# A change to a kernel

A Trainium2 kernel in raw Bass for eight cores. Each change is traced through the code before it is run; then its result is given, and at the end why.

## The inputs

From the reference program:

~~~python
D_MODEL = 2048
BATCH = 2
SEQ = 8192
DEPTH = 1
D_CONV = D_MODEL // 2
CONV_K = 31
D_SGU = D_MODEL // 2
SGU_GROUPS = 8
SGU_HEAD = D_SGU // SGU_GROUPS
CHUNK = 128
D_FF = 5632
FFN_K = 3
N_MOD = 6
D_IN = 2 * D_CONV + 2 * D_SGU + 2 * D_MODEL
EPS = 1e-6
def setup_inputs(seed: int = 0) -> dict:
    key = jax.random.key(seed)
    ks = jax.random.split(key, 24)
    L, D = DEPTH, D_MODEL
    n = lambda k, shape, s: jax.random.normal(k, shape, jnp.float32) * s
    return {
        "x": n(ks[0], (BATCH, SEQ, D), 1.0),
        "c": n(ks[1], (BATCH, D), 1.0),
        "w_ada": n(ks[2], (L, D, N_MOD * D), 0.5 * D ** -0.5),
        "b_ada": n(ks[3], (L, N_MOD * D), 0.01),
        "norm1_g": 1.0 + n(ks[4], (L, D), 0.02),
        "w_in": n(ks[5], (L, D, D_IN), D ** -0.5),
        "b_in": n(ks[6], (L, D_IN), 0.01),
        "conv_dw_w": n(ks[7], (L, CONV_K, D_CONV), CONV_K ** -0.5),
        "conv_dw_b": n(ks[8], (L, D_CONV), 0.01),
        "conv_ln_g": 1.0 + n(ks[9], (L, D_CONV), 0.02),
        "conv_ln_b": n(ks[10], (L, D_CONV), 0.01),
        "w_conv_out": n(ks[11], (L, D_CONV, D), D_CONV ** -0.5),
        "sgu_ln_g": 1.0 + n(ks[12], (L, D_SGU), 0.02),
        "sgu_ln_b": n(ks[13], (L, D_SGU), 0.01),
        "w_spatial": n(ks[14], (L, SGU_GROUPS, CHUNK, CHUNK), CHUNK ** -0.5),
        "b_spatial": 1.0 + n(ks[15], (L, SGU_GROUPS, CHUNK), 0.01),
        "w_sgu_out": n(ks[16], (L, D_SGU, D), D_SGU ** -0.5),
        "w_out": n(ks[17], (L, D, D), D ** -0.5),
        "norm2_g": 1.0 + n(ks[18], (L, D), 0.02),
        "w_up": n(ks[19], (L, D, 2 * D_FF), D ** -0.5),
        "ffn_dw_w": n(ks[20], (L, FFN_K, 2 * D_FF), FFN_K ** -0.5),
        "ffn_dw_b": n(ks[21], (L, 2 * D_FF), 0.01),
        "w_down": n(ks[22], (L, D_FF, D), D_FF ** -0.5),
        "final_g": 1.0 + n(ks[23], (D,), 0.02),
    }
~~~

## The kernel

This version passes the check below. Parts that the changes do not touch are left out, as marked.

~~~python
import numpy as np
from contextlib import ExitStack
import concourse.bass as bass
import concourse.mybir as mybir
from concourse.bass_utils import run_bass_kernel_spmd
F32 = mybir.dt.float32
BF16 = mybir.dt.bfloat16
AF = mybir.ActivationFunctionType
ALU = mybir.AluOpType
D = 2048
KC = 16
DC = 1024
CC = 8
CONV_K = 31
HALO = CONV_K - 1
EPS = 1e-6
NCORES = 8
SLOT_E = 2048
# ... lines 19 to 25 stand in the diff
    o = 0
    for name, n in items:
        off[name] = (o, n)
# ... lines 29 to 34 left out
        self.glu0, self.A = glu0, width - glu0
        self.own, self.lead = own, self.M - own
# ... lines 37 to 43 left out
        self.Q = self.M // 4
        self.nrm = ((0, width // 2), (width // 2, width // 2))
        self.uls = ((0, ulens[0]), (ulens[0], ulens[1]))
        self.fin = ((0, self.half), (self.half, self.half))
        self.h2 = 2 - self.lead
        self.q0 = 8 - (skip - glu0) // 4
class Cfg:
    def __init__(self):
# ... lines 52 to 54 left out
        self.st = (Stretch(0, 768, 124, 92, 640, (388, 256)), Stretch(768, 768, 0, 0, 768, (384, 384)),
                   Stretch(1536, 640, 0, 0, 640, (384, 256)))
        self.NTOK = 2176
# ... lines 58 to 64 stand in the diff
        self.head_u = 5
CFG = Cfg()
class Ring:
# ... lines 68 to 70 left out
        self.at = {}
    def put(self, key, freed):
        b = self.i
        self.at[key] = (b, self.freed[b])
        self.freed[b] = freed
        self.i = (b + 1) % self.n
# ... lines 77 to 84 left out
    def did(self, name, *key, by=1):
        self.n[name] = self.n.get(name, 0) + by
        self.seen[(name,) + key] = self.n[name]
        return self.sem(name), by
    def ev(self, name, *key):
        if self.known and (name,) + key not in self.known:
            raise KeyError((name,) + key)
        return self.sem(name), self.known.get((name,) + key, 1)
# ... lines 93 to 96 left out
def up_order(cfg, hh):
    n = cfg.head_u if hh == 0 else 0
    lo = hh * cfg.HK
    return ([(lo + i, s) for s in range(2) for i in range(n)]
            + [(lo + i, s) for i in range(n, cfg.HK) for s in range(2)])
ADA_N1 = tuple(b for q in range(8) for b in (8 + q, q))
ADA_GLU = {1: (16,), 3: (17,), 5: (18,), 7: (19,)}
ADA_V = {0: (20,), 1: (21,)}
ADA_U = {g: (22 + g,) for g in range(8)}
# ... lines 106 to 112 stand in the diff
NRM2_B = {0: (0, 1, 2, 3, 4, 5), 1: (6, 7, 8, 9, 10), 2: (11, 12, 13, 14, 15)}
def plan_buffers(cfg):
    bank, tmp, dt, xb = Ring(8), Ring(cfg.ntmp), Ring(cfg.ndt), Ring(cfg.nxs)
    def ada(t, blocks):
        if t == 0:
            for b in blocks:
                bank.put(("ada", b), ("mod", b))
# ... lines 120 to 131 left out
    for t in range(n_st):
        for j in range(CC):
            for s in range(2):
                bank.put(("gat", t, j, s), ("sig", t, j, s))
                bank.put(("val", t, j, s), ("glu", t, j, s))
                tmp.put(("sg", t, j, s), ("glu", t, j, s))
            if t > 0 and j == 0:
                stats(t - 1, 2)
            if t == 0 and j == 0:
# ... lines 141 to 153 stand in the diff
        for g in range(CC):
# ... lines 155 to 161 stand in the diff
                        dt.put(("t2", t, i, s), ("ub", t, i, s))
            ada(t, ADA_U.get(g, ()))
        for j in range(KC):
            for s in range(2):
                bank.put(("gb", t, j, s), ("sb", t, j, s))
# ... lines 167 to 207 left out
def _build(cfg, known):
    FC, HK, TM, NTOK, NOUT = cfg.FC, cfg.HK, cfg.TM, cfg.NTOK, cfg.NOUT
    ST = cfg.st
    NST = len(ST)
# ... lines 212 to 233 left out
    with ExitStack() as st:
        def sb(name, shape, dt):
            return st.enter_context(nc.sbuf_tensor(name, list(shape), dt))
        T_ = Tally(nc, st, known)
        did, ev = T_.did, T_.ev
        X = sb("X", [128, KC * TM], F32)
        x = X[:, :].rearrange("p (k t) -> p k t", t=TM)
# ... lines 241 to 256 stand in the diff
        bfull = G[:, AWW + 4096:AWW + 5120]
        wsp = G[:, 0:1024]
        bsp = G[:, 1024:2048]
        maskT = G[:, 2048:2176]
        sq2 = G[:, HK * TM // 2 - KC * TM // 2:].bitcast(BF16).rearrange("p (k t) -> p k t", t=TM)
        h = sb("h", [128, KC, TM + 2], BF16)
        S_ = sb("S", [128, KC * TM], BF16)
        S = S_[:, :].rearrange("p (k t) -> p k t", t=TM)
        ac16 = S_[:, 0:CC * TM].rearrange("p (g q) -> p g q", q=TQ)
        acsq = S_[:, CC * TM:].rearrange("p (g q) -> p g q", q=TQ)
        a2p = ac16
        acc = S_[:, 0:2 * TM].bitcast(F32)
# ... lines 269 to 278 stand in the diff
        xs = [sb(f"xs{i}", [128, 386], F32) for i in range(cfg.nxs)]
        rstd = sb("rstd", [128, TM], F32)
        mean = sb("mean", [128, TQ], F32)
        vecs = sb("vecs_s", [128, NV], F32)
        dv = sb("dv", [128, 96 + 2 * KC], F32)
        wsb = sb("wsb", [128, CC, 128], BF16)
        onesD = sb("onesD", [128, 128], BF16)
        onesP = sb("onesP", [128, 4, 32], BF16)
        ones1 = sb("ones1", [128, 128], BF16)
# ... lines 288 to 294 stand in the diff
        banks = [st.enter_context(nc.psum_tensor(f"bank{i}", [128, 512], F32)) for i in range(8)]
        def V(name, j):
            o, _ = voff[name]
            return vecs[:, o + j:o + j + 1]
# ... lines 299 to 302 left out
        def bk(*key):
            return banks[BANK[key][0]]
        def tm(*key):
            return tmps[TMP[key][0]]
# ... lines 307 to 313 left out
        o_cdw = voff["cdw4"][0]
# ... lines 315 to 327 left out
            def ada(t, blocks):
                if t == 0:
                    for b in blocks:
                        load(w_ada_d[2 * b], ("ada", b))
                        load(w_ada_d[2 * b + 1], ("ada", b))
# ... lines 333 to 368 left out
        def _(sp):
            def xload(key, k, c0, n):
                i, freed = XS[key]
                if freed:
                    sp.wait_ge(*ev(*freed))
                sp.dma_start(out=xs[i][:, 0:n], in_=xd[:, k, c0:c0 + n]).then_inc(*did(f"xs{i}", *key, by=16))
            sp.dma_start(out=vecs[:], in_=vecs_d).then_inc(*did("c_vecs", by=16))
            for q in range(4):
                sp.dma_start(out=x[:, 4 * q:4 * q + 4, :], in_=xd[:, 4 * q:4 * q + 4, 0:TM]).then_inc(
                    *did(f"xin{q}", by=16))
            sp.dma_start(out=maskT, in_=mask_d).then_inc(*did("c_mask", by=16))
            sp.dma_start(out=wsp, in_=wsp_d).then_inc(*did("c_wsp", by=16))
            sp.dma_start(out=bsp, in_=bsp_d).then_inc(*did("c_bsp", by=16))
# ... lines 382 to 387 stand in the diff
                for j0 in (0, 4):
                    sp.wait_ge(*ev("a2p", t, 4 * j0 + 15))
                    for r in range(4):
                        for f in range(4):
                            sp.dma_start(out=a2[32 * r:32 * r + 32, j0:j0 + 4, f, 0:Q],
                                         in_=by_r[32 * f:32 * f + 32, r, j0:j0 + 4, 0:Q]).then_inc(
                                *did("a2", t, by=16))
            for t, s_ in enumerate(ST):
                if t > 0:
                    sp.wait_ge(*ev("dmm", t - 1, 1, KC - 1, 1))
                    sp.wait_ge(*ev("bfull_out"))
                    sp.dma_start(out=bvbc, in_=bvbc_d).then_inc(*did("bvbc", t, by=16))
                    sp.dma_start(out=bfull, in_=bfull_d).then_inc(*did("bfin", t, by=16))
                    p = ST[t - 1]
                    for q in FIN_ORDER:
                        sp.wait_ge(*ev("fin", t - 1, 4 * q + 3))
# ... lines 404 to 409 stand in the diff
                        sp.wait_ge(*ev("vn", t, s_.chunks - 1))
                    sp.dma_start(out=x[:, 4 * q:4 * q + 4, 0:s_.M],
                                 in_=xd[:, 4 * q:4 * q + 4, s_.h0 + s_.m0:s_.h0 + s_.W]).then_inc(
                        *did(f"xres{q}", t, by=16))
# ... lines 414 to 432 left out
        def _(pe):
# ... lines 434 to 440 left out
            def bank(*key):
                b, freed = BANK[key]
                if freed:
                    pe.wait_ge(*ev(*freed))
                return banks[b]
            def mm(psap, pairs):
                n = len(pairs)
                for i, (l, r) in enumerate(pairs):
                    ins = pe.matmul(psap, lhsT=l, rhs=r, start=(i == 0), stop=(i == n - 1))
                return ins
            def ada(t, blocks):
                if t == 0:
                    for b in blocks:
                        b_ = bank("ada", b)
                        for c in range(2):
                            wv = w128(slot())
                            ins = mm(b_[:, c:c + 1], [(wv[:, k, :], csb[:, k:k + 1]) for k in range(KC)])
                        ins.then_inc(*did("ada", b))
            def stats(t, which, src, cols, squared, halves=(0, 1), nk=KC):
                for s in halves:
                    c0, n = cols[s]
                    b_ = bank("ms", t, which, s)
# ... lines 463 to 465 left out
            def mixed(t, s_, g):
                for s, (c0, n) in enumerate(s_.uls):
                    b_ = bank("smm", t, g, s)
                    if g == 0 and s == 0:
                        pe.wait_ge(*ev("vn", t, s_.chunks - 1))
                    at = 0
                    first = 0 if s_.lead else -1
                    if s == 0 and s_.lead:
                        mm(b_[:, 0:4], [(vn[:, 0, g * 128:(g + 1) * 128], wsb[:, g, 124:128])])
                        at = 4
                    for i in range((n - at) // 128):
                        ch = first + 1 + (3 * s) + i
                        ins = mm(b_[:, at:at + 128], [(vn[:, ch, g * 128:(g + 1) * 128], wsb[:, g, :])])
                        at += 128
                    ins.then_inc(*did("smm", t, g, s))
# ... lines 481 to 484 left out
            for t, s_ in enumerate(ST):
                for j in range(CC):
                    wg, wv = w128(slot()), w128(slot())
                    c = slice(0, 128)
                    for s, (c0, n) in enumerate(s_.glus):
                        lo = s_.glu0 + c0
                        b_ = bank("gat", t, j, s)
# ... lines 492 to 495 left out
                        b_ = bank("val", t, j, s)
                        mm(b_[:, :n], [(wv[:, k, c], h[:, k, lo:lo + n]) for k in range(KC)]).then_inc(
# ... lines 498 to 500 left out
                    if t == 0 and j == 0:
                        pe.wait_ge(*ev("ones1"))
                        for half in range(2):
                            b_ = bank("wsum", half)
                            pe.wait_ge(*ev("wsb", half * 4 + 3))
                            for gg in range(4):
                                g = half * 4 + gg
                                ins = mm(b_[:, gg * 128:(gg + 1) * 128], [(ones1[:], wsb[:, g, :])])
# ... lines 509 to 529 stand in the diff
                        for bb in range(2):
                            ins = mm(b_[:, bb * 256:(bb + 1) * 256],
# ... lines 532 to 538 stand in the diff
                            pe.wait_ge(*ev("acc", t, CC - 1))
                            mm(b_[:, :Q], [(lnw, ac16[:, i, 0:Q]) for i in range(NG)]).then_inc(*did("lnm", t))
                            b_ = bank("lnq", t)
                            pe.wait_ge(*ev("acq", t, CC - 1))
                            mm(b_[:, :Q], [(lnw, acsq[:, i, 0:Q]) for i in range(NG)]).then_inc(*did("lnq", t))
                    ada(t, ADA_V[vh])
                for g in range(CC):
                    wu = w128(slot())
                    c = slice(0, 128)
                    for s, (c0, n) in enumerate(s_.uls):
# ... lines 549 to 557 stand in the diff
                    wgb, wga = w128(slot()), w128(slot())
                    wcs = slot()[:, :].rearrange("p (h k c) -> p h k c", h=2, c=128)
                    c = slice(0, 128)
                    for s, (c0, n) in enumerate(s_.mix):
                        lo = s_.m0 + c0
                        mm(bank("gb", t, j, s)[:, :n], [(wgb[:, k, c], h[:, k, lo:lo + n]) for k in range(KC)]
# ... lines 564 to 566 left out
                        b_ = bank("yb", t, j, s)
                        if j == 0 and s == 0:
                            pe.wait_ge(*ev("ub", t, CC - 1, 1))
                        mm(b_[:, :n], [(wcs[:, 1, k, c], ub[:, k, c0:c0 + n]) for k in range(CC)]).then_inc(
                            *did("yb", t, j, s))
                        b_ = bank("ya", t, j, s)
# ... lines 573 to 579 left out
                for i, (j, s) in enumerate(order):
# ... lines 581 to 585 left out
                    b_ = bank("omm", t, j, s)
                    for k in range(KC):
                        if i in (0, 2):
                            pe.wait_ge(*ev("mrg", t, k, s))
                        ins = pe.matmul(b_[:, :n], lhsT=wo[j][:, k, :], rhs=S[:, k, c0:c0 + n],
# ... lines 591 to 593 left out
                for hh in range(2):
# ... lines 595 to 598 left out
                    for i, (jf, s) in enumerate(up_order(cfg, hh)):
# ... lines 600 to 602 left out
                        lo, n = s * s_.half, s_.half + 2
                        for half, name in ((1, "upg"), (0, "upv")):
                            b_ = bank(name, t, jf, s)
# ... lines 606 to 618 left out
                    for j in range(KC):
                        wd = w128(slot()), w128(slot())
                        for s, (c0, n) in enumerate(s_.fin):
# ... lines 622 to 624 left out
                            for kk in range(HK):
                                if j == 0 and kk == HK - 1:
                                    pe.wait_ge(*ev("g", t, hh * HK + HK - 1, s))
                                ins = pe.matmul(b_[:, :n], lhsT=wd[2 * kk // HK][:, kk % (HK // 2), :], rhs=gbuf[:, kk, c0:c0 + n],
# ... lines 629 to 632 left out
        def _(act):
# ... lines 634 to 661 left out
            for t, s_ in enumerate(ST):
                for j in range(CC):
                    for s, (c0, n) in enumerate(s_.glus):
                        sg = tmp("sg", t, j, s)
                        act.wait_ge(*ev("gat", t, j, s))
                        act.activation(out=sg[:, :n], in_=bk("gat", t, j, s)[:, :n], func=AF.Sigmoid,
                                       bias=V("b_agate", j), scale=1.0).then_inc(*did("sig", t, j, s))
                    if t > 0 and j == 0:
                        act.wait_ge(*ev("nt", t, 0, KC - 1, 1))
                        for s, (c0, n) in enumerate(ST[t - 1].fin):
# ... lines 672 to 682 stand in the diff
                    act.activation(out=acsq[:, 4 * j:4 * j + 4, 0:Q], in_=acb[:, 4 * j:4 * j + 4, 0:Q],
                                   func=AF.Square).then_inc(*did("acq", t, j))
                act.wait_ge(*ev("lnm", t))
                act.activation(out=mean[:, 0:Q], in_=bk("lnm", t)[:, :Q], func=AF.Identity).then_inc(
                    *did("mean", t))
                act.wait_ge(*ev("var", t))
                act.activation(out=rstd[:, 0:Q], in_=rstd[:, 0:Q], func=AF.Sqrt, bias=epsT[:],
                               scale=1.0).then_inc(*did("lstd", t))
                for j in range(CC):
                    act.wait_ge(*ev("lt", t, j))
                    for i in range(4 * j, 4 * j + 4):
                        act.activation(out=a2p[:, i, 0:Q], in_=acb[:, i, 0:Q], func=AF.Silu, bias=V("clb4", i),
# ... lines 695 to 701 stand in the diff
                               scale=1.0).then_inc(*did("vstd", t))
                for g in range(CC):
                    for s, (c0, n) in enumerate(s_.uls):
                        gu = tmp("gu", t, g, s)
                        act.wait_ge(*ev("umm", t, g, s))
                        act.activation(out=gu[:, :n], in_=bk("umm", t, g, s)[:, :n], func=AF.Gelu,
                                       bias=V("b_u", g), scale=1.0).then_inc(*did("ug", t, g, s))
                for j in range(KC):
                    for s, (c0, n) in enumerate(s_.mix):
                        sb_ = tmp("sb", t, j, s)
                        act.wait_ge(*ev("gb", t, j, s))
                        act.activation(out=sb_[:, :n], in_=bk("gb", t, j, s)[:, :n], func=AF.Sigmoid,
                                       bias=V("b_gb", j), scale=1.0).then_inc(*did("sb", t, j, s))
# ... lines 715 to 773 left out
        def _(dve):
            def dtmp(*key):
                i, freed = DT[key]
                if freed:
                    dve.wait_ge(*ev(*freed))
                return dts[i]
# ... lines 780 to 783 left out
            def scaled(t, which, k, s, src, g0, c0, n):
                d = dtmp("nt", t, which, k, s)
                dve.scalar_tensor_tensor(out=d[:, :n], in0=src, scalar=MOD(g0 + k),
                                         in1=rstd[:, c0:c0 + n], op0=ALU.mult, op1=ALU.mult).then_inc(
                    *did("nt", t, which, k, s))
            def ada(t, blocks):
                if t == 0:
                    for b in blocks:
                        dve.wait_ge(*ev("ada", b))
                        dve.tensor_tensor(out=dv[:, 2 * b:2 * b + 2], in0=bk("ada", b)[:, 0:2],
# ... lines 794 to 806 stand in the diff
                    dve.tensor_tensor(out=acc[:, c0:c0 + n], in0=S[:, sqk(0), c0:c0 + n], in1=S[:, sqk(1), c0:c0 + n],
                                      op=ALU.add).then_inc(*did("acc_", t, which, k, c0))
                elif k > 1:
                    dve.wait_ge(*ev("acc_", t, which, k - 1, c0))
                    dve.tensor_tensor(out=acc[:, c0:c0 + n], in0=acc[:, c0:c0 + n], in1=S[:, sqk(k), c0:c0 + n],
                                      op=ALU.add).then_inc(*did("acc_", t, which, k, c0))
            def split(t, which, n, last):
                dve.wait_ge(*ev("acc_", t, which, KC - 1, last))
                dve.tensor_copy(out=parts[:, 0, 0:n], in_=acc[:, 0:n]).then_inc(*did("hi", t, which))
                dve.wait_ge(*ev("hi", t, which))
                dve.tensor_tensor(out=parts[:, 1, 0:n], in0=acc[:, 0:n], in1=parts[:, 0, 0:n],
                                  op=ALU.subtract).then_inc(*did("parts", t, which))
# ... lines 819 to 844 left out
            for g in range(CC):
                dve.tensor_tensor(out=wsb[:, g, :], in0=wsp[:, g * 128:(g + 1) * 128], in1=maskT,
                                  op=ALU.mult).then_inc(*did("wsb", g))
            dve.wait_ge(*ev("wsb", CC - 1))
            for t, s_ in enumerate(ST):
                nT = s_.chunks
# ... lines 851 to 858 stand in the diff
                    squares(t - 1, 2, KC - 1, 0, p.M, ("sq", t - 1, 2, KC - 1))
                    split(t - 1, 2, p.M, 0)
                for j in range(CC):
# ... lines 862 to 870 stand in the diff
                        if t > 0 and j > 0:
                            for _ in range(4):
                                if n_fin < KC:
                                    final(t - 1, 4 * FIN_ORDER[n_fin // 4] + n_fin % 4)
                                    n_fin += 1
                    if t == 0 and j == 0:
                        dve.wait_ge(*ev("c_bsp"))
                        for half in range(2):
                            dve.wait_ge(*ev("wsum", half))
                            for gg in range(4):
                                g = half * 4 + gg
                                ins = dve.scalar_tensor_tensor(
                                    out=bfull[:, g * 128:(g + 1) * 128], in0=bk("wsum", half)[:, gg * 128:(gg + 1) * 128],
                                    scalar=V("slb", g), in1=bsp[:, g * 128:(g + 1) * 128], op0=ALU.mult, op1=ALU.add)
                            ins.then_inc(*did("bfull", half))
                        dve.wait_ge(*ev("bfull", 1))
                    if t > 0 and j == 0:
                        for s, (c0, n) in enumerate(ST[t - 1].fin):
# ... lines 889 to 895 stand in the diff
                    for i in (DG_GLU if t > 0 else DG_GLU0).get(j, ()):
# ... lines 897 to 925 stand in the diff
                                *did("msq", t))
                            dve.wait_ge(*ev("msq", t))
                            dve.wait_ge(*ev("lnq", t))
                            dve.tensor_tensor(out=r, in0=bk("lnq", t)[:, :Q], in1=r, op=ALU.subtract).then_inc(
                                *did("var", t))
# ... lines 931 to 937 stand in the diff
                                                  in1=mean[:, 0:Q].unsqueeze(1).broadcast_to([128, 4, Q])).then_inc(
                                    *did("ls", t, j))
                                dve.wait_ge(*ev("ls", t, j))
# ... lines 941 to 956 stand in the diff
                dve.wait_ge(*ev("vstd", t))
# ... lines 958 to 964 stand in the diff
                for g in range(CC):
                    for s, (c0, n) in enumerate(s_.uls):
                        d = dtmp("t2", t, g, s)
                        b_ = bk("smm", t, g, s)
                        dve.wait_ge(*ev("smm", t, g, s))
                        at = 0
                        bf = bfull[:, g * 128:(g + 1) * 128]
                        if s == 0 and s_.lead:
                            dve.scalar_tensor_tensor(out=d[:, 0:4], in0=b_[:, 0:4], scalar=V("slg", g),
                                                     in1=bf[:, 124:128], op0=ALU.mult, op1=ALU.add)
                            at = 4
                        q = (n - at) // 128
                        dve.scalar_tensor_tensor(
                            out=d[:, at:n].rearrange("p (q c) -> p q c", c=128),
                            in0=b_[:, at:n].rearrange("p (q c) -> p q c", c=128), scalar=V("slg", g),
                            in1=bf.unsqueeze(1).broadcast_to([128, q, 128]), op0=ALU.mult, op1=ALU.add).then_inc(
                            *did("t2", t, g, s))
                        dve.wait_ge(*ev("t2", t, g, s))
                        dve.wait_ge(*ev("ug", t, g, s))
                        dve.tensor_tensor(out=ub[:, g, c0:c0 + n], in0=d[:, :n], in1=tm("gu", t, g, s)[:, :n],
                                          op=ALU.mult).then_inc(*did("ub", t, g, s))
                    ada(t, ADA_U.get(g, ()))
                for j in range(KC):
                    for s, (c0, n) in enumerate(s_.mix):
                        sa, sb_ = tm("sa", t, j, s), tm("sb", t, j, s)
                        dve.wait_ge(*ev("sb", t, j, s))
                        dve.wait_ge(*ev("yb", t, j, s))
                        dve.tensor_tensor(out=sb_[:, :n], in0=sb_[:, :n], in1=bk("yb", t, j, s)[:, :n],
                                          op=ALU.mult).then_inc(*did("myb", t, j, s))
# ... lines 994 to 996 left out
                        dve.tensor_tensor(out=by4, in0=by4, in1=bk("ya", t, j, s)[:, :n].rearrange(
                            "p (f q) -> p q f", f=4), op=ALU.mult).then_inc(*did("mya", t, j, s))
                        dve.wait_ge(*ev("mya", t, j, s))
                        dve.tensor_tensor(out=S[:, j, c0:c0 + n], in0=sa[:, :n], in1=sb_[:, :n],
                                          op=ALU.add).then_inc(*did("mrg", t, j, s))
# ... lines 1002 to 1028 left out
                    dve.tensor_scalar(out=h[:, :, 0:2], in0=h[:, :, 0:2], scalar1=V("flag", 0), scalar2=None,
                                      op0=ALU.mult).then_inc(*did("hlead", t))
                for hh in range(2):
                    for i, (jf, s) in enumerate(up_order(cfg, hh)):
# ... lines 1033 to 1035 left out
                        for half, name, o in ((1, "upg", "og"), (0, "upv", "ov")):
                            o_, b_ = tm(o, t, jf, s)[:, :n], bk(name, t, jf, s)
# ... lines 1038 to 1098 left out
def prep_shared(cfg, inp):
    FC, HK, DFF = cfg.FC, cfg.HK, cfg.DFF
# ... lines 1101 to 1121 left out
    sh["eye4"] = np.ascontiguousarray(np.tile(np.eye(32, dtype=np.float32), (4, 1)))
    sh["ones_p"] = np.ascontiguousarray(np.kron(np.eye(4, dtype=np.float32), np.full((32, 32), 1.0 / DC, np.float32)))
    voff, NV = vec_layout(cfg)
    vecs = np.zeros((128, NV), np.float32)
    def put(name, arr):
        o, n = voff[name]
        assert arr.shape == (128, n), (name, arr.shape, n)
        vecs[:, o:o + n] = arr
# ... lines 1130 to 1132 left out
    put("b_aval", _fm(b_in[0:1024], CC))
    put("b_agate", _fm(b_in[1024:2048], CC))
    put("b_u", _fm(b_in[2048:3072], CC))
# ... lines 1136 to 1145 stand in the diff
    put("clb4", by32(inp["conv_ln_b"]))
    put("slg", _fm(f(inp["sgu_ln_g"])[0], CC))
    put("slb", _fm(f(inp["sgu_ln_b"])[0], CC))
    put("fdw", np.ascontiguousarray(f(inp["ffn_dw_w"])[0].reshape(3, 2 * FC, 128).transpose(2, 1, 0)).reshape(128, 2 * FC * 3))
# ... lines 1150 to 1153 left out
def make_in_maps(cfg, inp):
    x = np.asarray(inp["x"], np.float32)
    c = np.asarray(inp["c"], np.float32)
    B, S, _ = x.shape
# ... lines 1158 to 1162 left out
    for core in range(NCORES):
# ... lines 1164 to 1170 left out
        vecs = sh["vecs"].copy()
# ... lines 1172 to 1180 left out
def kernel(**inp):
    cfg = CFG
    x = np.asarray(inp["x"], np.float32)
    B, S, _ = x.shape
# ... lines 1185 to 1197 left out
~~~

## The check

Each version is built for the chip and then run in the instruction-level simulator with its race detector on. The run must end, and the outputs must be finite and agree with the reference within bounds. A version can fail by a data race, a semaphore race, a deadlock, NaN or inf, wrong values, a read of memory that it has not written, or a refusal by the build. The simulator fills memory that was never written with NaN and refuses most reads of bytes that still belong to an earlier tile. The race detector takes semaphore waits and drains, with what follows from them, as order. Queue order serves between TensorE's matmuls and transposes, except in the row-tile case below; on another engine it does not order a compute instruction's write after an earlier compute instruction's read, whatever the distance. It also counts as data races, when nothing orders them, two engines on one PSUM bank and 32-partition quadrant, reads included; two matmuls from different row tiles of one tiling mode into one bank and quadrant; and two Pool instructions in which different Q7 cores both read or both write the same 16 partitions, the cores being counted from each operand's start partition. A wait on an engine's compute instruction covers its earlier compute instructions. Most reads of SBUF or PSUM bytes last written under another tensor's name are refused, padding included.

## Change 1, to the kernel above

~~~diff
--- before.py
+++ after.py
@@ -19,7 +19,7 @@
 def vec_layout(cfg):
     FC = cfg.FC
     items = [("n1g", KC), ("n2g", KC), ("fg", KC), ("b_aval", CC), ("b_agate", CC), ("b_u", CC),
-             ("b_ga", KC), ("b_gb", KC), ("cdw4", CC * (CONV_K + 3) * 4), ("cdb4", 4 * CC), ("clg4", 4 * CC), ("clb4", 4 * CC),
+             ("b_ga", KC), ("b_gb", KC), ("cdw4", 4 * CC * 36), ("cdb4", 4 * CC), ("clg4", 4 * CC), ("clb4", 4 * CC),
              ("slg", CC), ("slb", CC), ("fdw", 2 * FC * 3), ("fdb", 2 * FC), ("bada", 96),
              ("flag", 1), ("cT", KC)]
     off = {}
@@ -58,7 +58,7 @@
         self.NOUT = 2048
         self.TM = 768
         self.nslot = 12
-        self.ntmp = 5
+        self.ntmp = 6
         self.ndt = 3
         self.nxs = 6
         self.tail_o = 6
@@ -106,7 +106,7 @@
 ADA_MRG = {2 * i + 1: (30 + i,) for i in range(7)}
 ADA_OUT = {2 * i + 4: (37 + i,) for i in range(3)}
 ADA_UP = {5 + 2 * i: (40 + i,) for i in range(8)}
-FIN_ORDER = (2, 0, 1, 3)
+FIN_ORDER = (0, 1, 3, 2)
 DG_GLU0 = {1: (0,), 2: (1,), 3: (2,), 4: (3,)}
 DG_GLU = {5: (0,), 6: (1,)}
 NRM2_A = {-4: (0, 1, 2, 3), -3: (4, 5, 6, 7), -2: (8, 9, 10, 11), -1: (12, 13, 14, 15)}
@@ -141,13 +141,14 @@
                 for half in range(2):
                     bank.put(("wsum", half), ("bfull", half))
             ada(t, ADA_GLU.get(j, ()))
-        for j in range(CC):
-            for r in range(4):
-                bank.put(("cmm", t, j, r), ("ac", t, j, r))
         for vh in range(2):
+            if vh == 1:
+                for j in range(CC):
+                    for b in range(2):
+                        bank.put(("cmm", t, j, b), ("ac", t, j, 2 * b + 1))
             for n in range(cfg.st[t].chunks):
                 bank.put(("vmm", t, vh, n), ("vadd", t, vh, n))
-                if vh == 0 and n == 1:
+                if vh == 1 and n == 1:
                     bank.put(("lnm", t), ("mean", t))
                     bank.put(("lnq", t), ("var", t))
             ada(t, ADA_V[vh])
@@ -155,7 +156,7 @@
             for s in range(2):
                 bank.put(("umm", t, g, s), ("ug", t, g, s))
                 tmp.put(("gu", t, g, s), ("ub", t, g, s))
-            for i in (g - 1, g)[:1 if g < CC - 1 else 2]:
+            for i in (g - 2, g - 1, g)[:1 if g < CC - 1 else 3]:
                 for s in range(2):
                     if i >= 0:
                         bank.put(("smm", t, i, s), ("t2", t, i, s))
@@ -241,16 +242,16 @@
         TQ = TM // 4
         NG = 4 * CC
         acb = X[:, CC * TM:].rearrange("p (g q) -> p g q", q=TQ)
-        vall = X[:, 0:6 * 1024].rearrange("p (n c) -> p n c", c=1024)
+        vall = X[:, 0:6 * 1024].rearrange("p (h n c) -> p n h c", h=2, c=512)
         XA = X[:, 0:CC * TM].bitcast(BF16)
         ub = XA[:, 0:CC * TM].rearrange("p (c t) -> p c t", t=TM)
-        NM = CONV_K + 3
-        DGE = NM * 128
+        NM = 9
+        DGE = 4 * NM * 128
         G = sb("G", [128, HK * TM // 2], F32)
         gbuf = G[:, :].bitcast(BF16).rearrange("p (c t) -> p c t", t=TM)
         AQ = 8 + TQ
         AWW = CC * AQ * 2
-        abuf = G[:, 0:AWW].bitcast(BF16).rearrange("p (c f q) -> p c f q", f=4, q=AQ)
+        abuf = G[:, 0:AWW].bitcast(BF16).rearrange("p (g q) -> p g q", q=AQ)
         a2 = G[:, 0:CC * TM // 2].bitcast(BF16).rearrange("p (c f q) -> p c f q", f=4, q=TQ)
         vn = G[:, AWW:AWW + 3072].bitcast(BF16).rearrange("p (n c) -> p n c", c=1024)
         bvbc = G[:, AWW + 3072:AWW + 4096]
@@ -269,10 +270,13 @@
         parts = S[:, 14:16, :]
         def sqk(k):
             return 2 + k % 14
-        DG_AT = (0, 1, 2, 3, 0, 2, 3, 0)
-        DG_BEFORE = (None, None, None, None, 0, 2, 3, 4)
-        dgs = [d.rearrange("p (m f c) -> p m f c", f=4, c=32)
-               for d in (G[:, AWW:AWW + DGE // 2].bitcast(BF16), S_[:, KC * TM - DGE:], XA[:, 0:DGE], XA[:, DGE:2 * DGE])]
+        glub = S_[:, 0:CC * TM].rearrange("p (c f q) -> p c f q", f=4, q=TQ)
+        DG_AT = (0, 1, 2, 3, 0, 2, 0, 2)
+        DG_BEFORE = (None, None, None, None, 0, 2, 4, 5)
+        XE = X[:, :].bitcast(BF16)
+        dgs = [d.rearrange("p (r m f c) -> p r m f c", r=4, f=4, c=32)
+               for d in (G[:, AWW:AWW + DGE // 2].bitcast(BF16), S_[:, KC * TM - DGE:], XA[:, CC * TM:CC * TM + DGE],
+                         XE[:, 2 * KC * TM - DGE:])]
         slots = [sb(f"slot{i}", [128, SLOT_E], BF16) for i in range(cfg.nslot)]
         tmps = [sb(f"tmp{i}", [128, 388], F32) for i in range(cfg.ntmp)]
         dts = [sb(f"dt{i}", [128, 388], F32) for i in range(cfg.ndt)]
@@ -288,7 +292,7 @@
         eye4 = sb("eye4_s", [128, 32], BF16)
         csb = sb("csb", [128, KC], BF16)
         hcar = sb("hcar", [128, KC, 2], BF16)
-        acar = sb("acar", [128, CC, 4, 8], BF16)
+        acar = sb("acar", [128, 4 * CC, 8], BF16)
         bnst = sb("bnst", [128, 6, 12], F32)
         bnmv = sb("bnmv", [128, 6, 4], F32)
         epsT = sb("epsT", [128, 1], F32)
@@ -382,6 +386,19 @@
             sp.dma_start(out=bvbc, in_=bvbc_d).then_inc(*did("bvbc", 0, by=16))
             sp.wait_ge(*ev("bfull", 1))
             sp.dma_start(out=bfull_d, in_=bfull).then_inc(*did("bfull_out", by=16))
+            def phases(t):
+                s_ = ST[t]
+                to = abuf[:, :, :].rearrange("p (j r) q -> p r j q", r=4)
+                nq = s_.A // 4
+                for j0 in (0, 4):
+                    sp.wait_ge(*ev("glu", t, j0 + 3, 1))
+                    if s_.lead:
+                        sp.wait_ge(*ev("aready", t, j0 + 3))
+                    for f in range(4):
+                        for r in range(4):
+                            sp.dma_start(out=to[32 * f:32 * f + 32, r, j0:j0 + 4, s_.q0:s_.q0 + nq],
+                                         in_=glub[32 * r:32 * r + 32, j0:j0 + 4, f, 0:nq]).then_inc(
+                                *did(f"ph{j0 // 4}", t, by=16))
             def channels(t):
                 Q = ST[t].Q
                 by_r = a2p.rearrange("p (j r) q -> p r j q", r=4)
@@ -404,6 +421,7 @@
                         sp.dma_start(out=yd[:, 4 * q:4 * q + 4, p.h0 + p.W - p.own - 128:p.h0 + p.W - 128],
                                      in_=x[:, 4 * q:4 * q + 4, p.lead:p.lead + p.own]).then_inc(
                             *did(f"yout{q}", t - 1, by=16))
+                phases(t)
                 channels(t)
                 for q in (2, 3, 1):
                     if q == 1:
@@ -509,21 +527,24 @@
                             ins.then_inc(*did("wsum", half))
                     ada(t, ADA_GLU.get(j, ()))
                 Q = s_.Q
-                for j in range(CC):
-                    cb = [bank("cmm", t, j, r) for r in range(4)]
-                    pe.wait_ge(*ev("dg", t, j))
-                    pe.wait_ge(*ev("glu", t, j, 1))
-                    pe.wait_ge(*(ev("aready", t, j) if s_.lead else ev("ahalo", t)))
-                    for m in range(NM):
-                        for r in range(4):
-                            rows = slice(32 * r, 32 * r + 32)
-                            q = (m + 2) // 4
-                            ins = pe.matmul(cb[r][:, :Q],
-                                            lhsT=dgs[DG_AT[j]][rows, m, :, :].rearrange("p f c -> p (f c)"),
-                                            rhs=abuf[rows, j, (m + 2) % 4, q:q + Q], start=(m == 0),
-                                            stop=(m == NM - 1))
-                    ins.then_inc(*did("cmm", t, j))
                 for vh in range(2):
+                    if vh == 1:
+                        for j in range(CC):
+                            pe.wait_ge(*ev("dg", t, j))
+                            if j % 4 == 0:
+                                pe.wait_ge(*ev(f"ph{j // 4}", t))
+                            if j == 0 and not s_.lead:
+                                pe.wait_ge(*ev("ahalo", t))
+                            for b in range(2):
+                                b_ = bank("cmm", t, j, b)
+                                for r in (2 * b, 2 * b + 1):
+                                    at = (r % 2) * TQ
+                                    for m in range(NM):
+                                        ins = pe.matmul(b_[:, at:at + Q],
+                                                        lhsT=dgs[DG_AT[j]][:, r, m, :, :].rearrange("p f c -> p (f c)"),
+                                                        rhs=abuf[:, 4 * j + r, m:m + Q], start=(m == 0),
+                                                        stop=(m == NM - 1))
+                                ins.then_inc(*did("cmm", t, j, b))
                     wv = [slot()[:, :].rearrange("p (k c) -> p k c", c=256) for _ in range(4)]
                     for n in range(s_.chunks):
                         b_ = bank("vmm", t, vh, n)
@@ -532,7 +553,7 @@
                                      [(h[:, k, n * 128:(n + 1) * 128], wv[2 * bb + k // 8][:, k % 8, :])
                                       for k in range(KC)])
                         ins.then_inc(*did("vmm", t, vh, n))
-                        if vh == 0 and n == 1:
+                        if vh == 1 and n == 1:
                             lnw = onesP[:, :, :].rearrange("p f c -> p (f c)")
                             b_ = bank("lnm", t)
                             pe.wait_ge(*ev("onesP"))
@@ -549,9 +570,10 @@
                         lo = s_.m0 + c0
                         mm(bank("umm", t, g, s)[:, :n], [(wu[:, k, c], h[:, k, lo:lo + n]) for k in range(KC)]
                            ).then_inc(*did("umm", t, g, s))
-                    if g > 0:
+                    if g > 1:
+                        mixed(t, s_, g - 2)
+                    if g == CC - 1:
                         mixed(t, s_, g - 1)
-                    if g == CC - 1:
                         mixed(t, s_, g)
                     ada(t, ADA_U.get(g, ()))
                 for j in range(KC):
@@ -672,11 +694,13 @@
                             std(t - 1, 2, s, c0, n)
                 Q = s_.Q
                 for j in range(CC):
-                    act.wait_ge(*ev("cmm", t, j))
                     if t > 0 and j % 4 == 0:
                         act.wait_ge(*ev(f"yout{2 + j // 4}", t - 1))
                     for r in range(4):
-                        act.activation(out=acb[:, 4 * j + r, 0:Q], in_=bk("cmm", t, j, r)[:, :Q],
+                        if r % 2 == 0:
+                            act.wait_ge(*ev("cmm", t, j, r // 2))
+                        at = (r % 2) * TQ
+                        act.activation(out=acb[:, 4 * j + r, 0:Q], in_=bk("cmm", t, j, r // 2)[:, at:at + Q],
                                        func=AF.Identity, bias=V("cdb4", 4 * j + r), scale=1.0).then_inc(
                             *did("ac", t, j, r))
                     act.wait_ge(*ev("ac", t, j, 3))
@@ -695,7 +719,7 @@
                                        scale=V("clg4", i)).then_inc(*did("a2p", t, i))
                 for n in range(s_.chunks):
                     act.wait_ge(*ev("vadd", t, 1, n))
-                    act.activation(out=vall[:, n, :], in_=vall[:, n, :], func=AF.Gelu).then_inc(*did("vg", t, n))
+                    act.activation(out=vall[:, n, :, :], in_=vall[:, n, :, :], func=AF.Gelu).then_inc(*did("vg", t, n))
                 nT = s_.chunks
                 act.wait_ge(*ev("bna", t, nT - 1))
                 act.activation(out=bnmv[:, 0:nT, 2], in_=bnmv[:, 0:nT, 1], func=AF.Sqrt, bias=epsT[:],
@@ -794,13 +818,13 @@
                                           in1=vecs[:, o_bada + 2 * b:o_bada + 2 * b + 2], op=ALU.add).then_inc(
                             *did("mod", b))
             def conv_build(t, j):
-                wj = vecs[:, o_cdw + j * NM * 4:o_cdw + (j + 1) * NM * 4]
+                wj = vecs[:, o_cdw + j * NM * 16:o_cdw + (j + 1) * NM * 16]
                 if DG_BEFORE[j] is not None:
-                    dve.wait_ge(*ev("cmm", t, DG_BEFORE[j]))
+                    dve.wait_ge(*ev("cmm", t, DG_BEFORE[j], 1))
                 dve.tensor_tensor(
-                    out=dgs[DG_AT[j]].rearrange("p m f c -> p (m f) c"),
-                    in0=eye4[:, :].unsqueeze(1).broadcast_to([128, NM * 4, 32]),
-                    in1=wj.unsqueeze(2).broadcast_to([128, NM * 4, 32]), op=ALU.mult).then_inc(*did("dg", t, j))
+                    out=dgs[DG_AT[j]].rearrange("p r m f c -> p (r m f) c"),
+                    in0=eye4[:, :].unsqueeze(1).broadcast_to([128, NM * 16, 32]),
+                    in1=wj.unsqueeze(2).broadcast_to([128, NM * 16, 32]), op=ALU.mult).then_inc(*did("dg", t, j))
             def squares(t, which, k, c0, n, done):
                 dve.wait_ge(*ev(*done))
                 if k == 1:
@@ -851,8 +875,7 @@
                 if t > 0:
                     dve.wait_ge(*ev("dmm", t - 1, 1, KC - 1, 1))
                     dve.wait_ge(*ev("acar", t - 1))
-                    dve.tensor_copy(out=abuf[:, :, :, 0:8].rearrange("p c f q -> p (c f) q"),
-                                    in_=acar[:, :, :, :].rearrange("p c f q -> p (c f) q")).then_inc(*did("ahalo", t))
+                    dve.tensor_copy(out=abuf[:, :, 0:8], in_=acar[:, :, :]).then_inc(*did("ahalo", t))
                 n_fin = 0
                 if t > 0:
                     p = ST[t - 1]
@@ -862,9 +885,9 @@
                     for s, (c0, n) in enumerate(s_.glus):
                         dve.wait_ge(*ev("sig", t, j, s))
                         dve.wait_ge(*ev("val", t, j, s))
-                        lo = s_.q0 + c0 // 4
+                        lo = c0 // 4
                         dve.scalar_tensor_tensor(
-                            out=abuf[:, j, :, lo:lo + n // 4],
+                            out=glub[:, j, :, lo:lo + n // 4],
                             in0=bk("val", t, j, s)[:, :n].rearrange("p (q f) -> p f q", f=4), scalar=V("b_aval", j),
                             in1=tm("sg", t, j, s)[:, :n].rearrange("p (q f) -> p f q", f=4), op0=ALU.add,
                             op1=ALU.mult).then_inc(*did("glu", t, j, s))
@@ -889,7 +912,7 @@
                             recip(t - 1, 2, s, c0, n)
                     if s_.lead:
                         dve.wait_ge(*ev("glu", t, j, 0))
-                        dve.tensor_scalar(out=abuf[:, j, :, 0:9], in0=abuf[:, j, :, 0:9], scalar1=V("flag", 0),
+                        dve.tensor_scalar(out=glub[:, j, :, 0:9], in0=glub[:, j, :, 0:9], scalar1=V("flag", 0),
                                           scalar2=None, op0=ALU.mult).then_inc(*did("aready", t, j))
                     if t == 0 and j == 1:
                         dve.wait_ge(*ev("c_eye"))
@@ -897,29 +920,32 @@
                         conv_build(t, i)
                     ada(t, ADA_GLU.get(j, ()))
                 Q = s_.Q
+                dve.wait_ge(*ev("bvbc", t))
                 if t > 0:
                     dve.wait_ge(*ev("yout0", t - 1))
-                    conv_build(t, 2)
-                    dve.wait_ge(*ev("yout1", t - 1))
-                    conv_build(t, 3)
-                for j in range(CC):
-                    if j + 4 < CC:
-                        conv_build(t, j + 4)
-                    dve.wait_ge(*ev("ac", t, j, 3))
-                    dve.tensor_copy(out=ac16[:, 4 * j:4 * j + 4, 0:Q], in_=acb[:, 4 * j:4 * j + 4, 0:Q]).then_inc(
-                        *did("acc", t, j))
-                if t + 1 < NST:
-                    dve.tensor_copy(out=acar[:, :, :, :].rearrange("p c f q -> p (c f) q"),
-                                    in_=abuf[:, :, :, Q:Q + 8].rearrange("p c f q -> p (c f) q")).then_inc(
-                        *did("acar", t))
-                dve.wait_ge(*ev("bvbc", t))
                 for vh in range(2):
+                    if vh == 1:
+                        Q = s_.Q
+                        for j in range(CC):
+                            if j + 4 < CC:
+                                conv_build(t, j + 4)
+                            dve.wait_ge(*ev("ac", t, j, 3))
+                            dve.tensor_copy(out=ac16[:, 4 * j:4 * j + 4, 0:Q], in_=acb[:, 4 * j:4 * j + 4, 0:Q]).then_inc(
+                                *did("acc", t, j))
+                        if t + 1 < NST:
+                            dve.tensor_copy(out=acar[:, :, :], in_=abuf[:, :, Q:Q + 8]).then_inc(*did("acar", t))
                     for n in range(nT):
                         dve.wait_ge(*ev("vmm", t, vh, n))
                         c = slice(vh * 512, (vh + 1) * 512)
-                        dve.tensor_tensor(out=vall[:, n, c], in0=bk("vmm", t, vh, n)[:, :], in1=bvbc[:, c],
+                        dve.tensor_tensor(out=vall[:, n, vh, :], in0=bk("vmm", t, vh, n)[:, :], in1=bvbc[:, c],
                                           op=ALU.add).then_inc(*did("vadd", t, vh, n))
-                        if vh == 0 and n == 1:
+                        if t > 0 and vh == 0 and n == 1:
+                            dve.wait_ge(*ev("yout1", t - 1))
+                            conv_build(t, 2)
+                        if t > 0 and vh == 0 and n == 3:
+                            dve.wait_ge(*ev("yout3", t - 1))
+                            conv_build(t, 3)
+                        if vh == 1 and n == 1:
                             r = rstd[:, 0:Q]
                             dve.wait_ge(*ev("mean", t))
                             dve.tensor_tensor(out=r, in0=mean[:, 0:Q], in1=mean[:, 0:Q], op=ALU.mult).then_inc(
@@ -931,7 +957,7 @@
                             dve.wait_ge(*ev("lstd", t))
                             dve.reciprocal(out=r, in_=r).then_inc(*did("lrstd", t))
                             dve.wait_ge(*ev("lrstd", t))
-                        if vh == 0 and n > 0:
+                        if vh == 1 and n > 0:
                             for j in {1: (0, 1), 2: (2, 3), 3: (4, 5), 4: (6, 7), 5: ()}[n]:
                                 a = acb[:, 4 * j:4 * j + 4, 0:Q]
                                 dve.tensor_tensor(out=a, in0=a, op=ALU.subtract,
@@ -941,16 +967,11 @@
                                 dve.tensor_tensor(out=a, in0=a, op=ALU.mult,
                                                   in1=rstd[:, 0:Q].unsqueeze(1).broadcast_to([128, 4, Q])).then_inc(
                                     *did("lt", t, j))
-                        if vh == 1 and n > 0:
-                            dve.wait_ge(*ev("vg", t, n - 1))
-                            dve.bn_stats(out=bnst[:, n - 1, 0:6], in_=vall[:, n - 1, 0:512])
-                            dve.bn_stats(out=bnst[:, n - 1, 6:12], in_=vall[:, n - 1, 512:1024]).then_inc(
-                                *did("bns", t, n - 1))
                     ada(t, ADA_V[vh])
-                dve.wait_ge(*ev("vg", t, nT - 1))
-                dve.bn_stats(out=bnst[:, nT - 1, 0:6], in_=vall[:, nT - 1, 0:512])
-                dve.bn_stats(out=bnst[:, nT - 1, 6:12], in_=vall[:, nT - 1, 512:1024]).then_inc(
-                    *did("bns", t, nT - 1))
+                for n in range(nT):
+                    dve.wait_ge(*ev("vg", t, n))
+                    dve.bn_stats(out=bnst[:, n, 0:6], in_=vall[:, n, 0, :])
+                    dve.bn_stats(out=bnst[:, n, 6:12], in_=vall[:, n, 1, :]).then_inc(*did("bns", t, n))
                 dve.wait_ge(*ev("bns", t, nT - 1))
                 for n in range(nT):
                     dve.bn_aggr(out=bnmv[:, n, 0:2], in_=bnst[:, n, :]).then_inc(*did("bna", t, n))
@@ -958,7 +979,8 @@
                 dve.reciprocal(out=bnmv[:, 0:nT, 2], in_=bnmv[:, 0:nT, 2]).then_inc(*did("vrstd", t))
                 dve.wait_ge(*ev("vrstd", t))
                 for n in range(nT):
-                    dve.tensor_scalar(out=vn[:, n, :], in0=vall[:, n, :], scalar1=bnmv[:, n, 0:1],
+                    dve.tensor_scalar(out=vn[:, n, :].rearrange("p (h c) -> p h c", h=2), in0=vall[:, n, :, :],
+                                      scalar1=bnmv[:, n, 0:1],
                                       scalar2=bnmv[:, n, 2:3], op0=ALU.subtract, op1=ALU.mult
                                       ).then_inc(*did("vn", t, n))
                 dve.wait_ge(*ev("bfin", t) if t > 0 else ev("bfull_out"))
@@ -1136,10 +1158,13 @@
     put("b_ga", _fm(b_in[4096:6144], KC))
     put("b_gb", _fm(b_in[6144:8192], KC))
     w = f(inp["conv_dw_w"])[0]
-    w4 = np.zeros((CONV_K + 3, 4, DC), np.float32)
-    for t in range(4):
-        w4[t:t + CONV_K, t] = w
-    put("cdw4", np.ascontiguousarray(w4.reshape((CONV_K + 3) * 4, CC, 128).transpose(2, 1, 0)).reshape(128, -1))
+    w4 = np.zeros((4, 9, 4, DC), np.float32)
+    for r in range(4):
+        for m in range(9):
+            for t in range(4):
+                if 0 <= 4 * m + r - t - 2 < CONV_K:
+                    w4[r, m, t] = w[4 * m + r - t - 2]
+    put("cdw4", np.ascontiguousarray(w4.reshape(4, 36, 4 * CC, 32).transpose(0, 3, 2, 1)).reshape(128, -1))
     by32 = lambda v: np.tile(f(v)[0].reshape(4 * CC, 32).T, (4, 1))
     put("cdb4", by32(inp["conv_dw_b"]))
     put("clg4", by32(inp["conv_ln_g"]))
~~~

### Trace

1. Inventory, in diff order.
   - `cdw4` becomes 4·8·36 = 1152 columns; `ntmp` goes 5 to 6.
   - `FIN_ORDER` becomes (0, 1, 3, 2).
   - In the plan, cmm moves into vh = 1 with two banks per j, lnm/lnq move to vh = 1, and smm lags umm by two g.
   - `vall` is split by half; `DGE` is 4·9·128 = 4608; `abuf` is 32 groups of 200.
   - `glub` is new in `S_[:, 0:6144]`; the `dgs` places and `DG_AT`/`DG_BEFORE` change; `acar` is reshaped.
   - SP gains `phases` (semaphores ph0, ph1).
   - PE conv becomes K = 128 matmuls and moves; `mixed` lags by two.
   - ACT cmm waits go per bank, and Gelu takes the 4-D `vall`.
   - DVE: conv_build, ahalo, glu to `glub`, aready, the conv block, bn_stats and vn change.
   - Host: `w4` is repacked.

2. Host weights. The old tap index m' satisfied m' + 2 = 4m + r, with weight w[m' - t]. The new w[4m + r - t - 2] for r in 0..3, m in 0..8 is the same set. Reshape (4, 36, 32, 32) then transpose (0, 3, 2, 1) gives partition 32·phase + channel, column group·36 + 4m + t. `phases` places `glub[32r.., j, f]` at `to[32f.., r, j]`, which is group 4j + r, partition 32·phase + channel. `wj` takes 144 columns per j in order (r m f). The layouts agree.

3. Operand shapes and PSUM. `lhsT` is [128, 128] and `rhs` is [128, Q]. With TQ = 192 the two r values of one bank take columns 0..191 and 192..383, inside 512 fp32. The second r's `start` clears the bank's bits, but the first r's nine matmuls are finished; the Trainium skill's PSUM page says that only bits, not data, are cleared. The sum stands.

4. Overlays in X. `dgs[2]` is XA 6144..10751, fp32 columns 3072..5375, under `vall` h = 1 (3072..6143). It is used at j = 2, 5, 7. The h = 1 vadd waits for vmm vh = 1, which PE issues after all cmm, and a wait covers earlier PE instructions. `dgs[3]` is fp32 9984..12287, under acb groups 20..31 (j = 5..7), used at j = 3 only; ACT writes them after `cmm 5`. Both close. For t > 0, yout0, yout1, yout3 precede vall h = 0 (k 0..3), dgs[2] (k 4..6) and dgs[3] (k 13..15); ACT waits yout2 and yout3.

5. `abuf` and `phases`. At t = 0, `wsp`, `bsp` and `maskT` lie in G 0..2175 under `abuf` (0..3199). SP waits `glu 0 3 1`, which covers the earlier DVE reads. With lead, q0 = 8 - (124 - 92)/4 = 0, nq = 676/4 = 169, and the conv reads up to Q + 8 = 161 + 8 = 169. Each ph semaphore gets 16 DMAs and PE waits the full count. ac16 overwrites `glub` j only after cmm j, behind ph0 or ph1. These close.

6. `glub` against `acc`, t > 0. `acc` is `S_[:, 0:2 * TM]`; `glub` j = 0 is `S_[:, 0:768]`. DVE runs `split(t - 1, 2, p.M, 0)`, whose last instruction reads `acc` and increments "parts". The next DVE writer is glu(t, 0, 0), after waits on sig and val only. Does either imply parts? By the bank plan the statistics matmuls follow the j = 0 gat and val, and the printed DVE code has no wait on parts there. DVE queue order does not order that write after the read. This looks like a data race from stretch 1 on.

7. smm lag and the bank ring at t = 0. The plan for one g is umm s0, umm s1, then smm of g - 2 (two banks) when g - 2 ≥ 0, then `ada(t, ADA_U.get(g, ()))`, one bank for block 22 + g. The ring has eight banks taken in turn. Let ada block 23 (g = 1) take position p.
   - g = 2: umm at p+1, p+2; smm(0) at p+3, p+4; ada 24 at p+5.
   - g = 3: umm at p+6, p+7; smm(1, s0) at p+8.
   
   Position p+8 is the same bank as p, and the entry says it is freed by ("mod", 23). PE's `bank("smm", 0, 1, 0)` therefore waits for mod 23.

8. When does DVE issue mod 23? DVE's loop over g is unchanged: for s it waits `smm t g s`, makes t2 and ub, and only after both s does it run `ada(t, ADA_U.get(g, ()))`. So mod 23 comes after `dve.wait_ge(*ev("smm", t, g, s))` with g = 1, s = 0. PE cannot issue the smm(0, 1, 0) matmuls before mod 23. DVE cannot reach mod 23 before smm(0, 1, 0). That is a cycle.

9. Does PE's order agree with the plan? PE at g > 1 calls `mixed(t, s_, g - 2)` after umm and before `ada`. It waits in `bank` before any smm matmul. `Ring.put` stores the earlier occupant's `freed`, and `pe.wait_ge(*ev(*freed))` applies it. Could mod 23 come from another instruction? `did("mod", b)` is printed in DVE's `ada`, once per block, at t == 0. Could a count reach 23's value by other increments? mod is counted in DVE order, so earlier blocks give smaller values. The cycle stands.

10. Check against the old lag. With lag one, smm(1, s0) came at g = 2, position p+3, on a different bank, and ada 23's bank was reused at p+8, in g = 3 as smm(2, s0); mod 23 precedes DVE's wait for that one. So the old order has no cycle and the two-g lag makes it. Position g = 0: ada 22 at p; g = 1 umm p+1, p+2, ada p+3; g = 2 umm p+4, p+5, smm(0) at p+6, p+7. Block 22 is safe, so g = 3 is the first stop.

11. tmp ring. gu takes two of six slots per g, so gu of g = 3 needs ub(0), whose smm(0) is issued in g = 2. That closes; the extra tmp was for this lag. The bank ring was not given the same allowance.

12. Growth of vecs is 256 bytes and of tmps 1552 bytes per partition; the total cannot be formed from the printed lines.

13. Weighing. The cycle between PE's wait on mod 23 before smm(0, 1, 0) and DVE's wait on smm(0, 1, 0) before mod 23 lies in the first stretch and holds on every schedule. The `acc`/`glub` race needs stretch 1, which is never reached. The forecast is that the run stops in stretch 0 at g = 3 of the SGU loop, as a deadlock.

Verdict before the run: it deadlocks (chance of passing: 3 in 100).

### Result

The version deadlocked.

~~~text
DeadlockException: Deadlock detected!
simulate(): machine quiescent with 5 timeline(s) still parked — deadlock:
  Core 0: DVE waits for PE, PE waits for DVE.
  Core 0: DVE is stuck at I-34647 (EventSemaphore, just before kernel.py:995): smm (Sem182) is 2 and must be >= 3. PE I-4702 (Matmult, kernel.py:467) would add 1, but comes 4 instructions after I-4698, where PE is stuck; 45 more instructions would add to it.
  Core 0: PE is stuck at I-4698 (EventSemaphore, just before kernel.py:467): mod (Sem163) is 23 and must be >= 24. DVE I-34660 (TensorTensor, kernel.py:817) would add 1, but comes 13 instructions after I-34647, where DVE is stuck; 24 more instructions would add to it.
  Core 0: SP is stuck at I-1809 (EventSemaphore, just before kernel.py:378): x1 (Sem153) is 0 and must be >= 1. DVE I-35023 (TensorScalarPtr, kernel.py:1031) would add 1, but comes 376 instructions after I-34647, where DVE is stuck; 95 more instructions would add to it.
  Core 0: PL is stuck at I-216 (EventSemaphore, just before kernel.py:329): ada (Sem114) is 25 and must be >= 26. PE I-4740 (Matmult, kernel.py:467) would add 1, but comes 42 instructions after I-4698, where PE is stuck; 22 more instructions would add to it.
  Core 0: ACT is stuck at I-30349 (EventSemaphore, just before kernel.py:731): ub (Sem184) is 2 and must be >= 3. DVE I-34652 (TensorTensor, kernel.py:1006) would add 1, but comes 5 instructions after I-34647, where DVE is stuck; 45 more instructions would add to it.
~~~

## Trying a fix

Steps 7 to 9 found the deadlock: PE's wait on mod (23, needs 24) is block 23's bank before smm(0, 1, 0), and DVE's wait on smm (2, needs 3) precedes mod 23. SP, PL and ACT only follow. The repair here frees block 23 before that wait; step 6's parts order is supplied too.

~~~diff
--- before.py
+++ after.py
@@ -882,4 +882,5 @@
                     squares(t - 1, 2, KC - 1, 0, p.M, ("sq", t - 1, 2, KC - 1))
                     split(t - 1, 2, p.M, 0)
+                    dve.wait_ge(*ev("parts", t - 1, 2))
                 for j in range(CC):
                     for s, (c0, n) in enumerate(s_.glus):
@@ -986,4 +987,5 @@
                 dve.wait_ge(*ev("bfin", t) if t > 0 else ev("bfull_out"))
                 for g in range(CC):
+                    ada(t, ADA_U.get(g, ()))
                     for s, (c0, n) in enumerate(s_.uls):
                         d = dtmp("t2", t, g, s)
@@ -1006,5 +1008,4 @@
                         dve.tensor_tensor(out=ub[:, g, c0:c0 + n], in0=d[:, :n], in1=tm("gu", t, g, s)[:, :n],
                                           op=ALU.mult).then_inc(*did("ub", t, g, s))
-                    ada(t, ADA_U.get(g, ()))
                 for j in range(KC):
                     for s, (c0, n) in enumerate(s_.mix):
~~~

DVE's ada at the head of each g needs only PE's block 22 + g, whose bank never waits for smm g's result. Even block 29, issued after smm 7, needs only ug(7, 0) for its bank, hence ub(4, 0). The block order and mod counts stay. The parts wait orders both acc reads before glub is written. The remaining risk is an overlay race in stretches 1 and 2, which the deadlock hid and which may rest on left-out lines. Chance of passing: 77 in 100.

The patched version passed the check.

The run confirms that both orders together pass; the patched version was not run on a chip, and neither hunk was tested alone, so the `parts` wait is not proven necessary. Moving DVE's `ada` cures the cycle and keeps the two-g lag. At g = 7 DVE now adds block 29 before it takes smm 7, although PE issues block 29 after smm 7.

## Why change 1 failed

A consumer must free ring banks in an order that the producer's own order allows: work that frees a bank may not sit behind a wait on the step for which that bank is needed. Before the change smm(0, 1, 0) reused block 22's bank, whose mod DVE issued before that wait.

A second rule did not cause this failure. The check does not take DVE's queue order as ordering a DVE write after DVE's earlier read of the same bytes; a wait or a drain, or what follows from them, must order the two. Formerly `glu` wrote `abuf` in G, away from `acc`.

A chip would hang too: the waits form a cycle in the code, and the Trainium skill's page on hangs names unsatisfiable semaphore waits as a cause.

The trace in hindsight. The forecast was right. Steps 7 and 8 decided it and hold. Step 11 agrees with the message: ACT passed g = 3 and parked on ub 3, which the six-slot ring puts at g = 4. Step 6's race between `split` reading `acc` and the write of `glub` lies in stretch 1, which the failing run never reached; the patched version adds `dve.wait_ge(*ev("parts", t - 1, 2))`, so no run shows the race by itself. Step 12 could form no space total; this version reached simulation, so space did not stop it.

To carry over. When a change delays one engine's issue of a step that shares a bank ring, replay the ring with the new order. Check that no work that frees a bank is queued behind a wait on a step that cannot be issued until that bank is free.
